# A change to a kernel

A Trainium2 kernel in raw Bass. Each change is traced through the code before it is run; then its result is given, and at the end why.

## The inputs

From the reference program:

~~~python
D_MODEL = 1024
BATCH = 1
SEQ = 256
DEPTH = 2
N_A_LAYERS = DEPTH // 2
N_B_LAYERS = DEPTH - N_A_LAYERS
N_DENSE = (DEPTH + 1) // 2
N_MOE = DEPTH // 2
CONV_K = 31
N_HEADS = 16
HEAD_DIM = D_MODEL // N_HEADS
MOBA_BLOCK = 256
MOBA_TOPK = 3
Q_CHUNK = 32
D_FF = ((8 * D_MODEL // 3 + 255) // 256) * 256
N_EXPERTS = 8
TOP_K_EXPERTS = 2
D_FF_EXPERT = 7 * D_MODEL // 2
ALPHA = (2.0 * DEPTH) ** 0.25
BETA = (8.0 * DEPTH) ** -0.25
LN_EPS = 1e-5
NEG_INF = -1e30
ADA_INIT = 0.5
DEPTH_2 = 1
CHUNK = 64
N_PREV_CHUNKS = 8
BAND = (N_PREV_CHUNKS + 1) * CHUNK
HEAD_DIM_2 = 64
N_HEADS_ATTN = 8
N_HEADS_RWKV = 8
D_ATTN = N_HEADS_ATTN * HEAD_DIM_2
D_RWKV = N_HEADS_RWKV * HEAD_DIM_2
REL_CLIP = 128
DECAY_LORA = 64
AAA_LORA = 64
MV_LORA = 32
GATE_LORA = 160
N_GROUPS = 4
EXPERTS_PER_GROUP = 8
N_EXPERTS_2 = N_GROUPS * EXPERTS_PER_GROUP
TOP_K_IN_GROUP = 2
D_EXPERT = 256
D_PLE = 256
DEEPNORM_ALPHA = (2 * DEPTH_2) ** 0.25
DEEPNORM_BETA = (8 * DEPTH_2) ** -0.25
Q0 = 0
def setup_inputs(seed=0):
    out = dict(first_inputs(seed))
    for name, value in second_inputs(seed + 1).items():
        if name != "x":
            out[name + "_2"] = value
    return out
def setup_inputs(seed=0):
    import zlib
    import numpy as np
    out = dict(_drawn_inputs(seed))
    spreads = {}
    factors = {'ada_b': 3.056,
     'conv_in_b': 4.486,
     'conv_dw_b': 4.397,
     'conv_norm_b': 5.362,
     'conv_out_b': 3.159,
     'kv_ada_b': 4.901,
     'router_b': 2.863,
     'rel_bias_2': 36.92,
     'decay_up_2': 7.658,
     'aaa_base_2': 6.919,
     'k_k_2': 54.183,
     'k_a_2': 8.0,
     'r_k_2': 3.43,
     'gn_g_2': 29.677,
     'gn_b_2': 38.956,
     'router_grp_bias_2': 8.0,
     'router_exp_bias_2': 21.713,
     'w_branch_attn_2': 2.682}
    for name, (base, spread) in spreads.items():
        noise = np.random.default_rng([zlib.crc32(name.encode()), seed]).standard_normal(out[name].shape)
        drawn = base * np.exp(spread * noise) if base else spread * noise
        out[name] = jnp.asarray(drawn.astype(out[name].dtype))
    for name, factor in factors.items():
        out[name] = (out[name] * factor).astype(out[name].dtype)
    return out
~~~

## The kernel

This version passes the check below. Parts that the changes do not touch are left out, as marked.

~~~python
import math
from contextlib import ExitStack
import concourse.bass as bass
from concourse import mybir
F32 = mybir.dt.float32
F32R = mybir.dt.float32r
I32 = mybir.dt.int32
ALU = mybir.AluOpType
ACT = mybir.ActivationFunctionType
AX = mybir.AxisListType.X
P = 128
UNIT = 2048
# ... lines 13 to 18 left out
class Tally:
# ... lines 20 to 22 left out
        self.banks, self.rot, self.occupant = {}, {}, {}
    def sem(self, name):
        if name not in self.sems:
            self.sems[name] = self.ctx.enter_context(self.nc.semaphore(name.replace(" ", "_")))
        return self.sems[name]
    def mark(self, label, sem, value):
        self.marks[label] = (sem, value)
    def at(self, label):
        if label not in self.marks and not self.known:
            return self.sem("stored"), 1
        sem, value = self.marks.get(label) or self.known[label]
        return self.sem(sem), value
class Engine:
    def __init__(self, tally, eng, name):
        self.t, self.eng, self.name = tally, eng, name
        self.stage = "start"
        self.last = None
    def tick(self, label=None):
        name = f"{self.name} {self.stage}"
        self.t.count[name] = self.t.count.get(name, 0) + 1
        self.last = (name, self.t.count[name])
        if label:
            self.t.mark(label, *self.last)
        return self.t.sem(name)
    def own(self):
        return self.t.sem(self.last[0]), self.last[1]
# ... lines 49 to 61 left out
    at, n = {}, 0
# ... lines 63 to 68 left out
        at[name] = n
        n += rows
    return at, n
def block_pair(nc, A, out, known):
    D, S = 1024, A["x"].shape[1]
    KT, TT = D // P, S // P
# ... lines 75 to 87 left out
    def add(key, w, c0, cols=256, kt=KT, split=True, r0=0):
        src = w[r0:r0 + kt * P, c0:c0 + cols].rearrange("(k p) n -> p k n", p=P)
        units.append((key, split, kt, cols, src))
# ... lines 91 to 101 left out
            add(("conv a", j), w, 256 * j)
        add(("conv g", j), w, D + 256 * j)
    ada(0, 2, 6)
    for j in range(4):
        add(("ada", 2, j), A["kv_ada_w"], 256 * j, split=False)
    for j in range(4):
        add(("conv_out", j), A["conv_out_w"][0], 256 * j)
    for j in range(4, 8):
        add(("ada", 2, j), A["kv_ada_w"], 256 * j, split=False)
    w13, w2 = A["ffn_w13"][0], A["ffn_w2"][0]
# ... lines 112 to 118 stand in the diff
    for j in range(NP):
        add(("ffn a", j), w13, 256 * j)
        add(("ffn b", j), w13, FF + 256 * j)
        if j:
            down(j - 1)
    down(NP - 1)
    ada(1, 1, 2)
    for j in range(4):
        add(("k", j), A["w_kv"], 256 * j)
    for j in range(4):
# ... lines 129 to 184 left out
    at_unit = {u[0]: n for n, u in enumerate(units)}
# ... lines 186 to 190 left out
    for u in units:
        split_before.append(split_before[-1] + u[1])
    with ExitStack() as ctx:
        T = Tally(nc, ctx, known)
        def sb(name, shape, dt=F32):
            return ctx.enter_context(nc.sbuf_tensor(name, shape, dt))
        raw_at = -(-nc.sbuf_base // 32) * 32
        ring_raw = sb("ring_raw", [P, RAW, UNIT])
        ring_hi = sb("ring_hi", [P, SPLIT, UNIT], F32R)
        ring_lo = sb("ring_lo", [P, SPLIT, UNIT], F32R)
# ... lines 201 to 207 stand in the diff
        GlF = nc.alloc_sbuf_tensor_at("GlF", [P, KT, S], F32, offset=g_at + 4 * KT * S)
        HhF = nc.alloc_sbuf_tensor_at("HhF", [P, KT, S], F32, offset=arena)
        HlF = nc.alloc_sbuf_tensor_at("HlF", [P, KT, S], F32, offset=arena + 4 * KT * S)
        tA, tB, tD, scr, tC = (sb(n, [P, KT, S]) for n in ("tA", "tB", "tD", "scr", "tC"))
        xg_hi = nc.alloc_sbuf_tensor_at("xg_hi", [P, 8, KT, P], F32R, offset=arena)
        xg_lo = nc.alloc_sbuf_tensor_at("xg_lo", [P, 8, KT, P], F32R, offset=arena + 4 * 8 * KT * P)
        cols = sb("cols", [P, KT, NROW])
        mods = sb("mods", [P, NV, KT])
        uT_at = nc.sbuf_base
        uT = sb("uT", [P, KT, PAD + S])
        psel = nc.alloc_sbuf_tensor_at("psel", [P, TT, 8 * P], F32R, offset=uT_at)
        gb = sb("gb", [P, KT])
        ident = sb("ident", [P, P])
# ... lines 221 to 224 left out
        stat = nc.alloc_sbuf_tensor_at("stat", [P, 2, S], F32, offset=mh_at)
        gg = nc.alloc_sbuf_tensor_at("gg", [P, 4, S], F32, offset=mh_at)[:, :, :]
# ... lines 227 to 235 left out
        before = sb("before", [P, P])
# ... lines 237 to 242 left out
        convd = nc.alloc_sbuf_tensor_at("convd", [P, KT, S], F32, offset=pselT_at)
        relb = nc.alloc_sbuf_tensor_at("relb", [P, HEADS2, S], F32, offset=pselT_at)
        held = {k: raw_at + 4 * UNIT * (at_unit[("w_out", k)] % RAW) for k in range(2)}
        XA2 = nc.alloc_sbuf_tensor_at("XA2", [P, HEADS2, 64], F32, offset=held[0])
        ZV2 = nc.alloc_sbuf_tensor_at("ZV2", [P, 512], F32, offset=held[0] + 4096)
        ArbT2 = nc.alloc_sbuf_tensor_at("ArbT2", [P, HEADS2, P], F32, offset=held[1])
        ArkT2 = nc.alloc_sbuf_tensor_at("ArkT2", [P, HEADS2, P], F32, offset=held[1] + 4096)
# ... lines 250 to 268 left out
        def weights(n):
            key, split, kt, c, _ = units[n]
            if split:
                s = split_before[n] % SPLIT
                return view(ring_hi, s, kt, c), view(ring_lo, s, kt, c)
            return view(ring_raw, n % RAW, kt, c), None
# ... lines 275 to 278 left out
        def take(pe, job, group="A"):
            i = T.rot.get(group, 0)
            T.rot[group] = i + 1
            b = GROUPS[group][i % len(GROUPS[group])]
            if T.occupant.get(b):
                pe.eng.wait_ge(*T.at("ev " + T.occupant[b]))
            T.occupant[b] = job
            T.banks[job] = b
            return bank[b]
        def ps(job):
            return bank[T.known.get("bank", {}).get(job, 0)]
# ... lines 290 to 348 left out
        def split_hi(act, upto):
            while nxt["act"] <= min(upto, len(units) - 1):
# ... lines 351 to 354 left out
                key, split, kt, c, _ = units[n]
# ... lines 356 to 363 left out
        def split_lo(dve, upto):
            while nxt["dve"] <= min(upto, len(units) - 1):
# ... lines 366 to 369 left out
                key, split, kt, c, _ = units[n]
# ... lines 371 to 382 left out
        def attention(pe, name, heads, Q, K, V, between=None):
# ... lines 384 to 405 left out
            def values(j):
# ... lines 407 to 410 left out
                for n in range(2):
                    h = 2 * j + n
                    mm(b[half(h)[1], 0:S], V[:, 0, 64 * h:64 * h + 64], prT[:, h % 3, 0:2 * P], start=True, stop=False,
                       skip_group_check=True)
                for n in range(2):
                    h = 2 * j + n
                    mm(b[half(h)[1], P:S], V[:, 1, 64 * h:64 * h + 64], prT[:, h % 3, 2 * P:3 * P], start=False,
                       stop=True, skip_group_check=True).then_inc(pe.tick(f"mm {name} o {h}"), 1)
# ... lines 419 to 428 left out
        def lora_pe(pe):
            mm = nc.tensor.matmul
            blk = lambda w, j, i: w[:, (2 * j + i) * P:(2 * j + i + 1) * P]
# ... lines 432 to 442 left out
        def gate_lora_pe(pe):
            mm = nc.tensor.matmul
            blk = lambda w, j, i: w[:, (2 * j + i) * P:(2 * j + i + 1) * P]
# ... lines 446 to 457 left out
        def head_sums_pe(pe, name, tile, ready):
            pe.eng.wait_ge(*T.at("head mask"))
            pe.eng.wait_ge(*T.at(ready))
# ... lines 461 to 465 left out
        def rwkv_pe(pe):
# ... lines 467 to 485 left out
            def tok(a):
                cs = slice(a * P, (a + 1) * P)
# ... lines 488 to 490 left out
            def outer(a, name, l, rr):
                cs = slice(a * P, (a + 1) * P)
# ... lines 493 to 552 left out
            def state_p(c):
# ... lines 554 to 556 left out
                for h in range(HEADS2):
                    r, i, _ = of_head(h)
# ... lines 559 to 561 left out
            def state_u(c):
                b0, _ = by_chunk(c)
# ... lines 564 to 573 left out
            def state_s(c):
                b0, _ = by_chunk(c)
# ... lines 576 to 587 left out
            def y_v(a):
# ... lines 589 to 591 left out
                for h in range(HEADS2):
                    mm(out_block(a, h), Vtok[:, a, 64 * h:64 * h + 64], ArkT[a][:, h, :], start=h < 2, stop=False,
                       skip_group_check=True)
            def y_s(c):
                _, t64 = by_chunk(c)
                a = c // 2
                pe.eng.wait_ge(*T.at(f"S {c}"))
                for h in range(HEADS2):
                    r, i, _ = of_head(h)
                    o = ps_y[a][r, i * P + 64 * (c % 2):i * P + 64 * (c % 2) + 64]
                    mm(o, Sc[r, i, :], rt_[r, i, t64], start=False, stop=False,
                       skip_group_check=True).then_inc(pe.tick(f"mm ys {c}"), 1)
            def y_u(a):
# ... lines 605 to 607 left out
                for h in range(HEADS2):
                    last = mm(out_block(a, h), U[:, 64 * h:64 * h + 64], ArbT[a][:, h, :], start=False, stop=True,
                              skip_group_check=True)
# ... lines 611 to 671 left out
        def shift_act(act):
            run = nc.scalar.activation
            act.eng.wait_ge(*T.at("mix 7"))
            run(tB[0:64, 7, :], tB[0:64, 4, :], ACT.Tanh).then_inc(act.tick("tanh w"), 1)
            run(tB[:, 5:7, :], tB[:, 5:7, :], ACT.Sigmoid).then_inc(act.tick("sigmoid g"), 1)
# ... lines 677 to 713 left out
        def rwkv_act(act):
# ... lines 715 to 761 left out
            run(gate_b[:, 0:4, :], gate_raw, ACT.Copy).then_inc(act.tick("gate raw"), 1)
# ... lines 763 to 785 left out
            act.eng.wait_ge(*T.at("gate raw"))
            for j in range(2):
                s = slice(4 * j, 4 * j + 4)
                run(gate_b[:, s, :], gate_b[:, s, :], ACT.Sigmoid).then_inc(act.tick("gate b"), 1)
# ... lines 790 to 795 left out
            for j in range(2):
                act.eng.wait_ge(*T.at(f"y out {j}"))
                s = slice(2 * j, 2 * j + 2)
                run(Hl[:, s, :], yw[:, s, :], ACT.Copy).then_inc(act.tick(f"hi wb {2 * j}"), 1)
# ... lines 800 to 808 left out
        def decay_dve(dve):
# ... lines 810 to 816 left out
            for k in range(4):
                for c in range(4):
                    cs = slice(64 * c, 64 * c + 64)
                    nc.vector.tensor_tensor_scan(uF[:, 256 * k + 64 * c:256 * k + 64 * c + 64],
                                                          ones[:, 0:64], wide[:, k, cs], 0.0, ALU.mult, ALU.add).then_inc(dve.tick(), 1)
# ... lines 822 to 868 left out
        def rwkv_dve(dve):
# ... lines 870 to 957 left out
            def y_lo(j):
                s, l = slice(2 * j, 2 * j + 2), slice(4 + 2 * j, 6 + 2 * j)
                dve.eng.wait_ge(*T.at(f"hi wb {2 * j}"))
                tt(Hl[:, l, :], yw[:, s, :], Hl[:, s, :].bitcast(F32), ALU.subtract).then_inc(dve.tick(f"lo wb {j}"), 1)
# ... lines 962 to 987 left out
        def tok_parts(m, j):
            s = (split_before[m.first] + 2) % SPLIT
            both = [ring[:, s, :].rearrange("p (a d) -> p a d", a=TT) for ring in (ring_hi, ring_lo)]
# ... lines 991 to 1000 left out
        def moe_pe(pe, m, H, counted=None):
# ... lines 1002 to 1065 left out
            def up(n, what, o):
# ... lines 1067 to 1072 left out
                wh, wl = (by_k(w) for w in halves(i))
# ... lines 1074 to 1079 left out
            def turn(n):
# ... lines 1081 to 1086 left out
                last.then_inc(pe.tick(f"mm {nm} turn {n}"), 1)
            def down(n):
# ... lines 1089 to 1097 left out
                for h, c in order:
                    i = m.unit(n, 4 + h)
                    wh, wl = (w.rearrange("p (k n) -> p k n", n=D) for w in halves(i))
                    o, ns = bank[DOWN + c][:, :], slice(512 * c, 512 * c + 512)
                    for k in range(2):
# ... lines 1103 to 1106 left out
                        last = mm(o, mh_hi[:, 2 * h + k, :], wl[:, k, ns], start=False, stop=end,
                                  skip_group_check=True)
                    if c:
                        finish(last, i, f"{nm} down {n}")
                    elif n == m.N - 1 and h:
                        last.then_inc(pe.tick(f"{nm} down half"), 1)
# ... lines 1113 to 1186 left out
        def moe_act(act, m, ahead=None, shifted=None):
# ... lines 1188 to 1193 left out
            def silu(n):
# ... lines 1195 to 1197 left out
                run(gate_act[n % 2], bank[gate_bank(n)][:, :], ACT.Silu).then_inc(act.tick(f"{nm} silu {n}"), 1)
            def turned(n):
                eng.wait_ge(*T.at(f"mm {nm} turn {n}"))
                run(mh_hi, bank[TURN][:, :].rearrange("p (k s) -> p k s", k=4), ACT.Copy)\
                    .then_inc(act.tick(f"{nm} turned_hi {n}"), 1)
            def y_hi(g):
                for c in range(2):
                    eng.wait_ge(*T.at(f"{nm} down half" if g == m.NG - 1 and c == 0 else f"{nm} down {(g + 1) * m.per - 1}"))
# ... lines 1206 to 1215 left out
            for j in range(4):
                act.eng.wait_ge(*T.at(f"mm {nm} tok {j}"))
                dst, _, src = tok_parts(m, j)
# ... lines 1219 to 1262 left out
        def moe_dve(dve, m, z, counted=None):
# ... lines 1264 to 1322 left out
            both = lambda t: t.unsqueeze(1).to_broadcast([P, TT, E])
# ... lines 1324 to 1328 left out
            tt(cum, cb[:, 0:2 * E].rearrange("p (a e) -> p a e", a=TT), both(off), ALU.add).then_inc(dve.tick(), 1)
            dve.eng.wait_ge(*dve.own())
            stt(has, cum, SLOTS - 0.5, sel[:, :, 0:E], ALU.is_lt, ALU.mult).then_inc(dve.tick(), 1)
            tt(slot, cum, both(first_slot[nm][:, :]), ALU.add).then_inc(dve.tick(), 1)
# ... lines 1333 to 1341 left out
            for hf in range(2):
                cs = slice(512 * hf, 512 * hf + 512)
                for a in range(TT):
                    ts(psel[:, a, cs], slots[:, cs], rmax[:, a, 7:8], None, ALU.is_equal).then_inc(dve.tick(), 1)
# ... lines 1346 to 1402 left out
            def hidden(n):
                eng.wait_ge(*T.at(f"{nm} silu {n}"))
                eng.wait_ge(*T.at(f"{nm} up {n} 3"))
                if n >= 2:
                    eng.wait_ge(*T.at(f"mm {nm} turn {n - 2}"))
                g, src = n // m.per, bank[value_bank(n)]
                w = 512 if m.G == 1 else 256
                for e in range(512 // w):
                    cs = slice(e * w, (e + 1) * w)
# ... lines 1412 to 1519 left out
        def rest_dve(dve, m, z, again=None):
# ... lines 1521 to 1524 left out
            with when_full(dve, m):
# ... lines 1526 to 1553 left out
                for k in range(KT):
                    z(k, tC[:, k, :]).then_inc(R("dve"), 1)
# ... lines 1556 to 1576 left out
        def conv_dve(dve, blocks, done, count=None):
            left = [(k, i) for i in range(TAPS) for k in blocks if (k, i) not in done][:count]
            for k, i in left:
# ... lines 1580 to 1582 left out
                else:
                    dve.eng.wait_ge(*done[k, i - 1])
                    ins = nc.vector.scalar_tensor_tensor(tA[:, k, :], uT[:, k, i:i + S],
# ... lines 1586 to 1611 left out
        def softmax_exp(act, name, heads, dst, between=None):
# ... lines 1613 to 1678 left out
        def _(eng):
# ... lines 1680 to 1684 left out
            def load(n):
                _, _, kt, c, src = units[n]
# ... lines 1687 to 1715 left out
            def spread():
                sp.eng.wait_ge(*T.at("m1 done"))
                sp.eng.wait_ge(*T.at("rel ready"))
# ... lines 1719 to 1777 left out
        def _(eng):
# ... lines 1779 to 1848 left out
            eng.tensor_copy(rel[:, 0:P - 1], rel[:, P - 1:P].to_broadcast([HEADS2, P - 1])).then_inc(pool.tick("rel ready"), 1)
# ... lines 1850 to 1868 left out
        def _(eng):
            pe = Engine(T, eng, "pe")
            mm = nc.tensor.matmul
            def ready(n):
                if units[n][1]:
                    pe.eng.wait_ge(T.sem("hi_done"), split_before[n] + 1)
                    pe.eng.wait_ge(T.sem("lo_done"), split_before[n] + 1)
                else:
                    landed(pe, n)
            def unit_end(ins, n, job=None):
                ins.then_inc(T.sem("unit_done"), 1)
                if job:
                    T.mark("mm " + job, "unit_done", done_at(n))
            def columns(key, job, Xh, Xl, fresh=None, group="A"):
                n = at_unit[key]
                kt, c = units[n][2], units[n][3]
                jobs = [job] if c <= 2 * P else [f"{job}.{i}" for i in range(c // (2 * P))]
                banks = [take(pe, i, group) for i in jobs]
                ready(n)
                wh, wl = weights(n)
                for blk in range(c // P):
                    o = banks[blk // 2][:, (blk % 2) * S:(blk % 2 + 1) * S]
                    for k in range(kt):
                        if fresh and blk == 0:
                            pe.eng.wait_ge(*T.at(f"hi {fresh} {k // 2 if fresh == 'convo' else k}"))
                            pe.eng.wait_ge(*T.at(f"lo {fresh} {k if fresh == 'a1 o' else k // 2}"))
                        cs = slice(blk * P, (blk + 1) * P)
                        mm(o, wh[:, k, cs], Xh[:, k, :], start=(k == 0), stop=False)
                        mm(o, wh[:, k, cs], Xl[:, k, :], start=False, stop=False)
                        last = mm(o, wl[:, k, cs], Xh[:, k, :], start=False, stop=(k == kt - 1))
                unit_end(last, n)
                for i in jobs:
                    T.mark("mm " + i, "unit_done", n + 1)
            def columns_by_block(named, Xh, Xl, fresh):
                ns = [at_unit[key] for key, _ in named]
                banks = [take(pe, job) for _, job in named]
                for k in range(KT):
                    pe.eng.wait_ge(*T.at(f"hi {fresh} {k // 2 if fresh == 'convo' else k}"))
                    pe.eng.wait_ge(*T.at(f"lo {fresh} {k // 2}"))
                    for n, b, (_, job) in zip(ns, banks, named):
                        if k == 0:
                            ready(n)
                        wh, wl = weights(n)
                        for blk in range(2):
                            o, cs = b[:, blk * S:(blk + 1) * S], slice(blk * P, (blk + 1) * P)
                            mm(o, wh[:, k, cs], Xh[:, k, :], start=(k == 0 and blk == 0), stop=False,
                               skip_group_check=True)
                            mm(o, wh[:, k, cs], Xl[:, k, :], start=False, stop=False, skip_group_check=True)
                            last = mm(o, wl[:, k, cs], Xh[:, k, :], start=False, stop=(k == KT - 1),
# ... lines 1918 to 1923 stand in the diff
                ready(n)
                wh, wl = weights(n)
                kt, c = units[n][2], units[n][3]
                for t in range(TT):
                    o = b[:, t * c:(t + 1) * c]
                    ts = slice(t * P, (t + 1) * P)
                    for k in range(kt):
                        mm(o, Xh[:, k, ts], wh[:, k, :], start=(k == 0), stop=False)
                        mm(o, Xl[:, k, ts], wh[:, k, :], start=False, stop=False)
                        last = mm(o, Xh[:, k, ts], wl[:, k, :], start=False, stop=(k == kt - 1))
                unit_end(last, n, job)
            to_turn = []
            def adaptive(l, j, turned):
                n = at_unit[("ada", l, j)]
                if j % 2 == 0:
                    take(pe, f"ada {l} {j // 2}")
                b = bank[T.banks[f"ada {l} {j // 2}"]]
                ready(n)
                w, _ = weights(n)
                for k in range(KT):
                    q = 32 * (k % 4)
                    last = mm(b[q:q + 32, (j % 2) * 256:(j % 2) * 256 + 256], cpad[:, k, :], w[:, k, :],
                              start=(k < 4), stop=(k >= 4), skip_group_check=True)
                unit_end(last, n, f"ada {l} {j // 2}" if j % 2 else None)
# ... lines 1948 to 1951 left out
            def turn_row(turned):
# ... lines 1953 to 1958 left out
                last.then_inc(pe.tick(f"mm turn {l} {p}"), 1)
            def transposes(job, pairs, group="A"):
                b = take(pe, job, group)
# ... lines 1962 to 1964 left out
            def keep_busy(n, group="A"):
# ... lines 1966 to 1968 left out
                for _ in range(n):
                    mm(bank[b][:, 0:P], ident[:, :], means[:, :], start=True, stop=True)
            pe.keep_busy = keep_busy
            def ln_stats(name, z, before=0, behind=0, order=range(KT), between=None, summed=False):
# ... lines 1973 to 1975 left out
                b = take(pe, "ln " + name)
                if summed:
                    pe.eng.wait_ge(*T.at(f"sum {name} 2"))
# ... lines 1979 to 2022 left out
            def conv_a_0(b, blk, k0):
                wh, wl = weights(at_unit["conv a", 0])
                o, cs = b[:, blk * S:(blk + 1) * S], slice(blk * P, (blk + 1) * P)
# ... lines 2026 to 2048 left out
            for what, which in conv_order:
# ... lines 2050 to 2062 left out
                for tap in (i, i + 1):
# ... lines 2064 to 2066 left out
                    for r in range(2):
                        rows = slice(64 * r, 64 * r + 64)
                        at = rows if tap == i else slice(64 - 64 * r, 128 - 64 * r)
                        last = mm((dw if tap == i else dx)[at, 0:S], diag[k, tap][rows, :], uT[rows, k, tap:tap + S],
                                  start=(i == 0), stop=(tap + 2 > last_tap(k)), skip_group_check=True)
# ... lines 2072 to 2078 left out
            for j in range(4):
                if j:
                    columns(("conv_out", j), f"out0 {j}", Gh, Gl)
                else:
                    columns_by_block([(("conv_out", 0), "out0 0")], Gh, Gl, "convo")
                    b3 = take(pe, "turn kv", "B")
                    for _ in range(2):
# ... lines 2086 to 2089 left out
            pe.stage = "ffn"
            acc = []
            late = list(range(4))
            def turned(l, p):
                if p % 2 == 0:
                    take(pe, f"turn {l} {p // 2}", "C" if p == 10 else "A")
                return bank[T.banks[f"turn {l} {p // 2}"]][:, 4 * (p % 2):4 * (p % 2) + 4]
            def ffn_down(j):
                n = at_unit[("ffn2", j)]
                if j == 0:
                    acc.extend(take(pe, f"ffn acc {i}", "D") for i in range(4))
                pe.eng.wait_ge(*T.at(f"fh {j}"))
                pe.eng.wait_ge(*T.at(f"fl {j}"))
                ready(n)
                wh, wl = weights(n)
                for cb in range(KT):
                    cs = slice(cb * P, (cb + 1) * P)
                    o = acc[cb // 2][:, (cb % 2) * S:(cb % 2 + 1) * S]
                    for k in range(2):
                        g = 2 * (j % 4) + k
                        first = j == 0 and cb % 2 == 0 and k == 0
                        end = j == NP - 1 and k == 1
                        mm(o, wh[:, k, cs], Gh[:, g, :], start=first, stop=False, skip_group_check=True)
                        mm(o, wh[:, k, cs], Gl[:, g, :], start=False, stop=False, skip_group_check=True)
# ... lines 2114 to 2134 stand in the diff
            ln_stats("ln1", tA, between=lambda: adaptive(1, 6, None))
            adaptive(1, 7, None)
            turn_row(turned)
            turn_row(turned)
            keep_busy(8)
            pe.stage = "attn"
            columns_by_block([(("k", j), f"k {j}") for j in range(2)], Hh, Hl, "kv")
            for j in range(2, 4):
                columns(("k", j), f"k {j}", Hh, Hl)
            for j in range(4):
                rows_of(("v", j), f"v {j}", Hh, Hl)
            pe.eng.wait_ge(*T.at("Gh q"))
            pe.eng.wait_ge(*T.at("Gl q"))
            for j in range(4):
                columns(("q", j), f"q {j}", Gh, Gl)
# ... lines 2150 to 2154 left out
            attention(pe, "a1", HEADS, tD, tB, tC[:, :, :].rearrange("p (a k) t -> p a (k t)", a=TT), between)
            for j in range(4):
                columns(("wo", j), f"wo {j}", Hh, Hl, None if j else "a1 o")
# ... lines 2158 to 2169 left out
            columns_by_block([(("rw", j), f"rw {j}") for j in range(2)], Hh, Hl, "b2")
            for j in range(2, 8):
                columns(("rw", j), f"rw {j}", Hh, Hl)
            for j in range(2):
                rows_of(("v2", j), f"v2 {j}", Hh, Hl)
            lora_pe(pe)
            columns(("q2", 0), "q2 0", Hh, Hl)
            gate_lora_pe(pe)
            columns(("q2", 1), "q2 1", Hh, Hl)
            head_sums_pe(pe, "ss", norms, "k squared")
            for j in range(2):
                columns(("k2", j), f"k2 {j}", Hh, Hl)
            columns(("ga", 0), "ga 0", Hh, Hl)
            head_sums_pe(pe, "rk", wide, "r k")
            for j in range(1, 4):
                columns(("ga", j), f"ga {j}", Hh, Hl)
# ... lines 2186 to 2198 left out
            pe.eng.wait_ge(*T.at("Hl mix"))
# ... lines 2200 to 2208 left out
            def projected(i):
# ... lines 2210 to 2212 left out
                wh, wl = weights(n)
                for blk in (2 * i, 2 * i + 1):
                    o, cs = b[:, (blk % 2) * S:(blk % 2 + 1) * S], slice(blk * P, (blk + 1) * P)
# ... lines 2216 to 2239 left out
        def _(eng):
# ... lines 2241 to 2267 left out
            def row_out(l, p, ahead=2):
# ... lines 2269 to 2271 left out
                if n >= 3:
                    act.eng.wait_ge(*T.at("mm turn %d %d" % pairs[n - 3]))
# ... lines 2274 to 2277 left out
            run(cpad[:, :, 0], ps("ccol")[:, 0:KT], ACT.Silu).then_inc(act.tick("ev ccol"), 1)
# ... lines 2279 to 2336 left out
            for j in range(4):
                split_hi(act, at_unit[("conv g", j)] + 2)
                act.eng.wait_ge(*T.at(f"mm conv g {j}"))
                for b in range(2):
                    k = 2 * j + b
                    run(tC[:, k, :], ps(f"conv g {j}")[:, b * S:(b + 1) * S], ACT.Sigmoid,
                                 bias=col("conv_in_b", k, 1)).then_inc(act.tick(f"ev conv g {j}"), 1)
                T.mark(f"gate {j}", *act.last)
# ... lines 2345 to 2347 left out
            for j in range(4):
                act.eng.wait_ge(*T.at(f"normed conv {j}"))
                for k in (2 * j, 2 * j + 1):
                    run(tD[:, k, :], tA[:, k, :], ACT.Silu, bias=col("conv_norm_b", k),
# ... lines 2352 to 2358 left out
            def gated(l, v, key, job, bias=None):
                for j in range(4):
                    split_hi(act, at_unit[(key, j)] + 2)
                    if key == "wo" and j == 3:
# ... lines 2363 to 2365 left out
                    for b in range(2):
                        k = 2 * j + b
                        run(tB[:, k, :], ps(f"{job} {j}")[:, b * S:(b + 1) * S], ACT.Identity,
# ... lines 2369 to 2372 left out
            split_hi(act, at_unit[("ffn b", 0)])
            ln("ln0")
            affine_hi("ffnin", "ln0", Hh, range(0, 4))
            row_out(2, 2, 0)
            affine_hi("ffnin", "ln0", Hh, range(4, 6))
            row_out(2, 3, 0)
            affine_hi("ffnin", "ln0", Hh, range(6, KT))
            act.stage = "ffn"
            late = list(range(4))
# ... lines 2382 to 2400 stand in the diff
                                row_out(1, i // 2)
            split_hi(act, at_unit[("k", 1)])
            for i in range(4):
                act.eng.wait_ge(*T.at(f"ffn down {NP - 1}"))
                act.eng.wait_ge(*T.at("mods 0 5"))
                for b in range(2):
                    k = 2 * i + b
                    run(tB[:, k, :], ps(f"ffn acc {i}")[:, b * S:(b + 1) * S], ACT.Identity,
                                 scale=mod(0, 5, k)).then_inc(act.tick(f"ev ffn acc {i}"), 1)
                T.mark(f"gated ffn {i}", *act.last)
# ... lines 2411 to 2420 left out
            for j in range(4):
# ... lines 2422 to 2425 left out
                run(tB[:, 2 * j:2 * j + 2, :], ps(f"k {j}")[:, :].rearrange("p (k t) -> p k t", k=2),
                             ACT.Copy).then_inc(act.tick(f"ev k {j}"), 1)
                T.mark(f"a1 kT {j}", *act.last)
            V = tC[:, :, :].rearrange("p (a k) t -> p a (k t)", a=TT)
# ... lines 2430 to 2485 left out
            for key, dst, sc in (("q2", Q2, 0.125), ("k2", K2, 1.0)):
                for j in range(2):
                    split_hi(act, at_unit[(key, j)] + 2)
                    act.eng.wait_ge(*T.at(f"mm {key} {j}"))
                    run(dst[:, 2 * j:2 * j + 2, :],
                                 ps(f"{key} {j}")[:, :].rearrange("p (k t) -> p k t", k=2), ACT.Copy, scale=sc).then_inc(act.tick(f"ev {key} {j}"), 1)
# ... lines 2492 to 2562 left out
        def _(eng):
# ... lines 2564 to 2639 left out
            def sum_of_blocks(name, j):
                dve.eng.wait_ge(*dve.own())
                tt(tC[:, 0:2, :], tA[:, 0:2, :] if j == 1 else tC[:, 0:2, :], tA[:, 2 * j:2 * j + 2, :], ALU.add)\
                    .then_inc(dve.tick(f"sum {name} {j}"), 1)
            def residual(name, job, key, l=None):
                for j in range(4):
# ... lines 2646 to 2650 left out
                    for k in (2 * j, 2 * j + 1):
                        stt(tA[:, k, :], xT[:, k, :], ALPHA, tB[:, k, :], ALU.mult, ALU.add).then_inc(dve.tick(f"z {name} {k}"), 1)
# ... lines 2653 to 2663 left out
            def biased(job, vectors):
                for i, (l, v) in enumerate(vectors):
                    dve.eng.wait_ge(*T.at(f"mm turn {l} {2 * v + 1}"))
                for i, (l, v) in enumerate(vectors):
                    row = ROW["ada_b"] + VEC(l, v) if l < 2 else ROW["kv_ada_b"] + v
                    tt(mods[:, VEC(l, v), :], ps(job)[:, 8 * i:8 * i + 8], cols[:, :, row], ALU.add)\
                        .then_inc(dve.tick("ev " + job), 1)
                for l, v in vectors:
                    T.mark(f"mods {l} {v}", *dve.last)
            def first_half(h):
                for v in range(2):
                    dve.eng.wait_ge(*T.at(f"mm turn 0 {2 * v + h}"))
                for v in range(2):
                    s = slice(4 * h, 4 * h + 4)
                    tt(mods[:, VEC(0, v), s], ps(f"turn first {h}")[:, 4 * v:4 * v + 4],
                       cols[:, s, ROW["ada_b"] + VEC(0, v)], ALU.add).then_inc(dve.tick(f"ev turn first {h}"), 1)
# ... lines 2680 to 2682 left out
            for j in range(4):
# ... lines 2684 to 2690 left out
                s = slice(2 * j, 2 * j + 2)
                dve.eng.wait_ge(*T.at(f"hi conv {2 * j + 1}"))
                dve.eng.wait_ge(*dve.own())
                tt(Hl[:, s, :], tD[:, s, :], Hh[:, s, :].bitcast(F32), ALU.subtract).then_inc(dve.tick(f"lo conv {j}"), 1)
                if j == 1:
                    split_lo(dve, at_unit[("conv a", 0)])
            T.mark("Hl conv", *dve.last)
            done = {}
            for j in range(4):
                split_lo(dve, at_unit[("conv g", j)] + 2)
                dve.eng.wait_ge(*T.at(f"mm conv a {j}"))
                dve.eng.wait_ge(*T.at(f"gate {j}"))
                dve.eng.wait_ge(*T.at("u padded"))
                for b in range(2):
                    k = 2 * j + b
                    stt(uT[:, k, PAD:PAD + S], ps(f"conv a {j}")[:, b * S:(b + 1) * S],
                                 col("conv_in_b", k), tC[:, k, :], ALU.add, ALU.mult).then_inc(dve.tick(f"ev conv a {j}"), 1)
# ... lines 2708 to 2714 left out
            def in_conv_norm():
                split_lo(dve, at_unit[("conv_out", 0)])
                biased("turn rest", [(0, v) for v in range(2, 6)])
            ln("conv", None, in_conv_norm)
            halves_lo("convo", Gl, tD, Gh)
            split_lo(dve, at_unit[("conv_out", 1)])
            T.mark("Gl conv", *dve.last)
            dve.eng.wait_ge(*T.at("mods 0 2"))
            tt(gb[:, :], cols[:, :, ROW["conv_out_b"]], mods[:, VEC(0, 2), :], ALU.mult).then_inc(dve.tick("gb"), 1)
            fold_in("ffnin")
            residual("ln0", "out0", "conv_out")
            ln("ln0", None, lambda: split_lo(dve, at_unit[("ffn b", 0)]), ("ffnin", tD, Hl, Hh))
            T.mark("Hl ffn", *dve.last)
            biased("turn kv", [(2, 0), (2, 1)])
            affine("ln_g", "ln_b", 0)
# ... lines 2730 to 2746 stand in the diff
                                ALU.subtract).then_inc(dve.tick(f"fl {j}"), 1)
            split_lo(dve, at_unit[("k", 1)])
            fold_in("kv")
            residual("ln1", "ffn", None)
            ln("ln1", low=("kv", tD, Hl, Hh))
            dve.stage = "attn"
            T.mark("Hl kv", *dve.last)
            biased("turn 1 1", [(1, 1)])
            dve.eng.wait_ge(*dve.own())
            fold_in("q")
            dve.eng.wait_ge(*dve.own())
            split_lo(dve, at_unit[("k", 2)])
            affine_lo("q", tB, Gl, Gh, range(0, 3))
            split_lo(dve, at_unit[("k", 3)])
            affine_lo("q", tB, Gl, Gh, range(3, 4))
# ... lines 2762 to 2764 left out
            for key in ("k", "v", "q"):
                for j in range(4):
                    split_lo(dve, at_unit[(key, j)] + (2 if key == "q" and j == 3 else 2))
            def between(i):
                if i >= 5 and (i - 5) % 4 == 0 and i <= 13:
                    v = 2 + (i - 5) // 4
                    biased(f"turn 1 {v}", [(1, v)])
                if i == 18:
                    split_lo(dve, at_unit[("wo", 0)])
            softmax_rest(dve, "a1", HEADS, lambda h, c0, w: (alibi[:, c0:c0 + w], 2.0 ** (-8.0 * (h + 1) / HEADS)), Hl, Hh, between)
            T.mark("Hl wo", *dve.last)
# ... lines 2776 to 2792 left out
            moe_dve(dve, m1, z_of_m1, lambda: biased("turn 1 5", [(1, 5)]))
# ... lines 2794 to 2796 left out
            ln("ln4", low=("b2", xT, Hl, Hh))
            T.mark("Hl b2", *dve.last)
# ... lines 2799 to 2801 left out
            for j in range(8):
# ... lines 2803 to 2810 left out
                for i in range(w):
                    blk = 2 * j + i
# ... lines 2813 to 2848 left out
            dve.eng.wait_ge(*T.at("gate a"))
# ... lines 2850 to 2857 left out
            dve.eng.wait_ge(*T.at("gate b"))
            for j in range(2):
                split_lo(dve, at_unit[("wb", j)] + 2)
                for i in range(2):
# ... lines 2862 to 2866 left out
                    tt(tC[:, k:k + 2, :], tC[:, k:k + 2, :], MA[:, k:k + 2, :], ALU.add).then_inc(dve.tick(f"f mix {2 * j + i}"), 1)
# ... lines 2868 to 2894 left out
            for j in range(4):
                split_lo(dve, at_unit[("pg", j)] + 2)
                dve.eng.wait_ge(*T.at(f"gate p {j}"))
# ... lines 2898 to 2902 left out
                for k in (2 * j, 2 * j + 1):
                    stt(tA[:, k, :], xT[:, k, :], ALPHA2, tB[:, k, :], ALU.mult, ALU.add).then_inc(dve.tick(f"z ln7 {k}"), 1)
# ... lines 2905 to 2915 left out
def kernel(**inputs):
# ... lines 2917 to 2928 left out
    _, known = program({})
    nc, _ = program(known)
    r = _run(nc, [arrays], core_ids=[0])
    return r.results[0]["out_0"]
~~~

## The check

Each version is built for the chip and then run in the instruction-level simulator with its race detector on. The run must end, and the outputs must be finite and agree with the reference within bounds. A version can fail by a data race, a semaphore race, a deadlock, NaN or inf, wrong values, a read of memory that it has not written, or a refusal by the build. The simulator fills memory that was never written with NaN and refuses most reads of bytes that still belong to an earlier tile.

## Change 1, to the kernel above

~~~diff
--- before.py
+++ after.py
@@ -112,7 +112,7 @@
     late = [("ada", 1, j) for j in range(4)]
     def down(j):
         add(("ffn2", j), w2, 0, D, 2, r0=256 * j)
-        for _ in range(3):
+        for _ in range(4):
             if late:
                 key = late.pop(0)
                 add(key, A["ada_w"][1], 256 * key[2], split=False)
@@ -201,7 +201,8 @@
         bank = [ctx.enter_context(nc.psum_tensor(f"bank{i}", [P, 512], F32)) for i in range(8)]
         xT = sb("xT", [P, KT, S])
         arena = nc.sbuf_base
-        Hh, Hl = sb("Hh", [P, KT, S], F32R), sb("Hl", [P, KT, S], F32R)
+        Hboth = sb("Hboth", [P, 2, KT, S], F32R)
+        Hh, Hl = Hboth[:, 0, :, :], Hboth[:, 1, :, :]
         g_at = nc.sbuf_base
         Gh, Gl = sb("Gh", [P, KT, S], F32R), sb("Gl", [P, KT, S], F32R)
         GhF = nc.alloc_sbuf_tensor_at("GhF", [P, KT, S], F32, offset=g_at)
@@ -1918,6 +1919,21 @@
                                       skip_group_check=True)
                         if k == KT - 1:
                             unit_end(last, n, job)
+            def stacked(key, job):
+                n = at_unit[key]
+                banks = [take(pe, f"{job}.{blk}") for blk in range(2)]
+                ready(n)
+                wh, wl = weights(n)
+                for blk in range(2):
+                    o, cs = banks[blk], slice(blk * P, (blk + 1) * P)
+                    both = o[:, :].rearrange("p (i t) -> p i t", i=2)
+                    for k in range(KT):
+                        mm(both, wh[:, k, cs], Hboth[:, :, k, :], start=(k == 0), stop=False, skip_group_check=True)
+                        last = mm(o[:, 0:S], wl[:, k, cs], Hh[:, k, :], start=False, stop=(k == KT - 1),
+                                  skip_group_check=True)
+                    if blk == 0:
+                        last.then_inc(pe.tick(f"mm {job}.0"), 1)
+                unit_end(last, n, f"{job}.1")
             def rows_of(key, job, Xh, Xl):
                 n = at_unit[key]
                 b = take(pe, job)
@@ -2114,21 +2130,23 @@
                         last = mm(o, wl[:, k, cs], Gh[:, g, :], start=False, stop=end, skip_group_check=True)
                 unit_end(last, n)
                 T.mark(f"ffn down {j}", "unit_done", n + 1)
-                for _ in range(3):
+                for _ in range(4):
                     if late:
                         adaptive(1, late.pop(0), turned)
                         if not late:
                             turn_row(turned)
             for j in range(NP):
                 if j:
-                    columns(("ffn a", j), f"ffn a {j}", Hh, Hl)
+                    stacked(("ffn a", j), f"ffn a {j}")
                 else:
                     columns_by_block([(("ffn a", 0), "ffn a 0")], Hh, Hl, "ffnin")
                     for _ in range(2):
                         turn_row(lambda l, p: b3[:, 4 * p:4 * p + 4])
-                columns(("ffn b", j), f"ffn b {j}", Hh, Hl)
                 if j:
+                    stacked(("ffn b", j), f"ffn b {j}")
                     ffn_down(j - 1)
+                else:
+                    columns(("ffn b", j), f"ffn b {j}", Hh, Hl)
             ffn_down(NP - 1)
             adaptive(1, 4, None)
             adaptive(1, 5, None)
@@ -2382,19 +2400,22 @@
             for j in range(NP + 1):
                 if j < NP:
                     split_hi(act, at_unit[("ffn b", j)] + 2)
-                    act.eng.wait_ge(*T.at(f"mm ffn a {j}"))
-                    if j >= 4:
-                        act.eng.wait_ge(*T.at(f"fh {j - 4}"))
-                        act.eng.wait_ge(*T.at(f"fl {j - 4}"))
-                    run(tB[:, 2 * (j % 4):2 * (j % 4) + 2, :],
-                                 ps(f"ffn a {j}")[:, :].rearrange("p (k t) -> p k t", k=2), ACT.Silu).then_inc(act.tick(f"ev ffn a {j}"), 1)
+                    g = 2 * (j % 4)
+                    if j:
+                        act.eng.wait_ge(*T.at(f"sum ffn a {j}"))
+                        run(tB[:, g:g + 2, :], tB[:, g:g + 2, :], ACT.Silu).then_inc(act.tick(f"gate ffn {j}"), 1)
+                    else:
+                        act.eng.wait_ge(*T.at(f"mm ffn a {j}"))
+                        run(tB[:, g:g + 2, :], ps(f"ffn a {j}")[:, :].rearrange("p (k t) -> p k t", k=2), ACT.Silu)\
+                            .then_inc(act.tick(f"ev ffn a {j}"), 1)
+                        T.mark(f"gate ffn {j}", *act.last)
                     act.eng.wait_ge(*T.at(f"f ffn {j}"))
                     if j >= 4:
                         act.eng.wait_ge(*T.at(f"ffn down {j - 4}"))
                     g = 2 * (j % 4)
                     run(Gh[:, g:g + 2, :], tC[:, g:g + 2, :], ACT.Copy).then_inc(act.tick(f"fh {j}"), 1)
                 if j:
-                    for _ in range(3):
+                    for _ in range(4):
                         if late:
                             i = late.pop(0)
                             if i % 2:
@@ -2730,17 +2751,31 @@
             dve.stage = "ffn"
             for j in range(NP + 1):
                 if j < NP:
+                    if j == 2:
+                        biased("turn 1 0", [(1, 0)])
                     split_lo(dve, at_unit[("ffn b", j)] + 2)
-                    if j == 3:
-                        biased("turn 1 0", [(1, 0)])
-                    dve.eng.wait_ge(*T.at(f"mm ffn b {j}"))
-                    dve.eng.wait_ge(*T.at(f"ev ffn a {j}"))
-                    if j >= 4:
-                        dve.eng.wait_ge(*T.at(f"fh {j - 4}"))
-                        dve.eng.wait_ge(*T.at(f"ffn down {j - 4}"))
                     g = 2 * (j % 4)
-                    tt(tC[:, g:g + 2, :], tB[:, g:g + 2, :],
-                                ps(f"ffn b {j}")[:, :].rearrange("p (k t) -> p k t", k=2), ALU.mult).then_inc(dve.tick(f"ev ffn b {j}"), 1)
+                    def sums(job, dst):
+                        for i in range(2):
+                            b = ps(f"{job}.{i}")
+                            dve.eng.wait_ge(*T.at(f"mm {job}.{i}"))
+                            nc.vector.tensor_copy(dst[:, g + i, :], b[:, 0:S]).then_inc(dve.tick(), 1)
+                            dve.eng.wait_ge(*dve.own())
+                            tt(dst[:, g + i, :], dst[:, g + i, :], b[:, S:2 * S], ALU.add)\
+                                .then_inc(dve.tick(f"ev {job}.{i}"), 1)
+                            T.mark(f"sum {job}", *dve.last)
+                    if j:
+                        sums(f"ffn a {j}", tB)
+                        sums(f"ffn b {j}", tC)
+                        dve.eng.wait_ge(*T.at(f"gate ffn {j}"))
+                        dve.eng.wait_ge(*dve.own())
+                        tt(tC[:, g:g + 2, :], tB[:, g:g + 2, :], tC[:, g:g + 2, :], ALU.mult).then_inc(dve.tick(), 1)
+                    else:
+                        dve.eng.wait_ge(*T.at(f"mm ffn b {j}"))
+                        dve.eng.wait_ge(*T.at(f"gate ffn {j}"))
+                        tt(tC[:, g:g + 2, :], tB[:, g:g + 2, :],
+                           ps(f"ffn b {j}")[:, :].rearrange("p (k t) -> p k t", k=2), ALU.mult)\
+                            .then_inc(dve.tick(f"ev ffn b {j}"), 1)
                     T.mark(f"f ffn {j}", *dve.last)
                     dve.eng.wait_ge(*T.at(f"fh {j}"))
                     tt(Gl[:, g:g + 2, :], tC[:, g:g + 2, :], Gh[:, g:g + 2, :].bitcast(F32),
~~~

### Trace

1. The diff, hunk by hunk.
   - `down(j)` queues up to four `ada` units after each `ffn2` unit instead of three.
   - `Hh` and `Hl` become views of one tensor `Hboth`, `[P, 2, KT, S]` F32R.
   - A new `stacked` takes two banks, `{job}.0` and `{job}.1`, and streams 512 columns.
   - The PE loop uses `stacked` for j >= 1 and runs up to four `adaptive` calls per `ffn_down`, while any are left.
   - ACT now applies Silu in place in `tB` for j >= 1, and its waits on `fh`/`fl` j-4 go.
   - DVE moves `biased("turn 1 0")` to the top of j = 2, adds `sums` into `tB` and `tC`, and loses its waits on `fh` and `ffn down` j-4.

2. Does the new tensor move any alias? With KT = 8 and S = 256, each half is 8192 bytes. `Hboth[:, 0]` starts at `arena` and `Hboth[:, 1]` at `arena + 4*KT*S`, which is where `HhF` and `HlF` point. The total stays 16384 bytes, so `g_at` and everything after it stay put.

3. Operands of `stacked`. `Hboth[:, :, k, :]` is `[128, 2, 256]`: the partition is dim 0, and the later dims step inside the row. `both` is `[128, 2, 256]` over one 2 KiB bank, with 512 fp32 columns out. That meets the one-bank limit the Trainium skill gives in its PSUM page. The stationary slice has 128 columns. These operands are legal.

4. Accumulation. At k = 0 the `wh` matmul has `start=True` over all 512 columns; the next seven add. Each `wl` matmul has `start=False` on columns 0:256, whose bits are already set. Thus half 0 holds wh·Hh + wl·Hh and half 1 holds wh·Hl, the same three products as before. Is the missing `stop` on columns 256:512 harmful? The Trainium skill says `last_mm` has no effect. `values` in attention likewise never stops columns 0:P of its output, with the same `skip_group_check=True`, and that version passes the check, simulator included.

5. Names of banks and marks. `stacked` makes jobs `ffn a 1.0` and `ffn a 1.1`. `mm ffn a 1.0` comes from `pe.tick`, and `mm ffn a 1.1` from `unit_end`. DVE waits on exactly these, and ticks `ev ffn a 1.0` and `ev ffn a 1.1`, the labels `take` waits for. The same holds for `ffn b`. For j = 0 the old names stay, with `ev ffn a 0` on ACT also marked as `gate ffn 0`. `sum ffn a j` is marked twice, and the second mark, i = 1, stands in `known` when ACT is traced on the second pass. DVE finishes in queue order, so i = 0 is covered.

6. `sums` at j = 1 (g = 2): `tensor_copy` writes `tB[:, 2, :]`, then `wait_ge(*dve.own())`, then the add reads it and one PSUM operand. VectorE allows one PSUM tensor input. DVE may read bank .0 while PE fills bank .1; these are different banks provided group A rotates over at least two. `columns_by_block` takes two jobs together for `k`, which needs that as well.

7. Gate and product. ACT waits for `sum ffn a 1`, then applies Silu in place. DVE waits for `gate ffn 1` and for its own last `tC` sum before the product, and `f ffn 1` marks that product. The subtraction into `Gl` follows `fh 1`, which ACT issues after `f ffn 1`, so its read of `tC` is ordered too.

8. Removed waits, at j = 4 and j = 10.
   - `tB` slot reuse: ACT's gate at j-4 precedes the DVE product through `gate ffn`, and that product precedes the new DVE writes through DVE's own wait for `fh` in that earlier trip, since ACT issues that copy after waiting for `f ffn`.
   - `tC` reuse: ACT's copy at j-4 is closed by DVE's own `wait_ge(*T.at(f"fh {j}"))` in that earlier trip.
   - `Gl` reuse against PE's `ffn_down(j - 4)`: DVE no longer waits directly. ACT does, with `act.eng.wait_ge(*T.at(f"ffn down {j - 4}"))` before `fh j`, and DVE waits for `fh j` before writing `Gl`. The chain is complete.
   - After trip 10, ACT reuses `tB` only after `ffn down 10`, which follows `fl 10`.

9. Unit order. The list becomes ffn a 0, ffn b 0, ffn a 1, ffn b 1, ffn2 0, ada 0 to 3, ffn a 2, ffn b 2. PE executes that order: at j = 1 it does both stacked jobs, `ffn_down(0)`, then four adaptive units. ACT pops the same four at j = 1 and calls `row_out(1, 0)` and `row_out(1, 1)`. The `unit_done` thresholds stay matched.

10. Could `biased` at j = 2 hang? It waits for `mm turn 1 1`. PE reaches that in `ffn_down(0)`, needing `fh 0`, `fl 0`, the `ffn2 0` split and ACT's rows. DVE's `split_lo(ffn b 1 + 2)` at j = 1 reaches ada 0, hence covers `ffn2 0`. ACT's rows come after `fh 1`, which needs DVE through `sum ffn a 1` and `f ffn 1`. If `row_out` splits two units past ada 3, it reaches ffn b 2; that load needs an older raw slot, which for two or more slots is at latest ada 3, freed by PE. Moving `biased` ahead of `split_lo` lets a later `take` of the turn bank proceed. The bodies of `row_out` and `turn_row` are left out.

11. Could `split_lo` at a middle j wait on PE while PE waits on DVE? It runs to ffn a j+1, whose ring slot belongs to an earlier unit. With SPLIT of three or more that is ffn a j or older, and the banks for it come from trip j-1. With SPLIT of two it would be ffn b j, which four banks serve from trip j-1, but three would not. `GROUPS` and `SPLIT` are left out. `ffn acc` holds four banks, so A has at most four here. The printed lines show no cycle.

12. Later rotation: ten trips add two takes each, 20 in all. With four banks the rotation afterwards is unchanged; otherwise `take` still guards each bank by its occupant.

13. Weighing. No ordering gap was found, and the arithmetic is the same sum. The riskiest access is the `Gl` write at j >= 4 without its own wait on `ffn down`; ACT's wait before `fh j` closes it. What remains is a hang through unseen bank and ring sizes. The forecast is a pass.

Verdict before the run: it passes the check (chance of passing: 83 in 100).

### Result

The version passed the check. It also gave the right result on a Trainium2 chip.

## Why change 1 passed

A near version read memory that it had not written, or went out of bounds:

~~~text
RuntimeError: Attempt to read data for sbuf tensor Hboth_51 (id: 16) accessed memory that's potentially conflicting with
  - Hh (line 196, 
~~~

From that version to this one:

~~~diff
--- before.py
+++ after.py
@@ -202,10 +202,10 @@
         xT = sb("xT", [P, KT, S])
         arena = nc.sbuf_base
-        Hh, Hl = sb("Hh", [P, KT, S], F32R), sb("Hl", [P, KT, S], F32R)
+        Hboth = sb("Hboth", [P, 2, KT, S], F32R)
+        Hh, Hl = Hboth[:, 0, :, :], Hboth[:, 1, :, :]
         g_at = nc.sbuf_base
         Gh, Gl = sb("Gh", [P, KT, S], F32R), sb("Gl", [P, KT, S], F32R)
         GhF = nc.alloc_sbuf_tensor_at("GhF", [P, KT, S], F32, offset=g_at)
         GlF = nc.alloc_sbuf_tensor_at("GlF", [P, KT, S], F32, offset=g_at + 4 * KT * S)
-        Hboth = nc.alloc_sbuf_tensor_at("Hboth", [P, 2, KT, S], F32R, offset=arena)
         HhF = nc.alloc_sbuf_tensor_at("HhF", [P, KT, S], F32, offset=arena)
         HlF = nc.alloc_sbuf_tensor_at("HlF", [P, KT, S], F32, offset=arena + 4 * KT * S)
@@ -2752,7 +2752,7 @@
             for j in range(NP + 1):
                 if j < NP:
+                    if j == 2:
+                        biased("turn 1 0", [(1, 0)])
                     split_lo(dve, at_unit[("ffn b", j)] + 2)
-                    if j == 3:
-                        biased("turn 1 0", [(1, 0)])
                     g = 2 * (j % 4)
                     def sums(job, dst):
~~~

The easiest place to break was the new operand `Hboth[:, :, k, :]` in `stacked`. It reads both halves with one access, while the values are written through the names `Hh` and `Hl`.

What keeps it right is `Hboth = sb("Hboth", [P, 2, KT, S], F32R)` with `Hh, Hl = Hboth[:, 0, :, :], Hboth[:, 1, :, :]`. There is one tensor, so a write to `Hh` is a write to `Hboth`.

The near version kept `Hh` and `Hl` as two `sb` tensors and laid `Hboth` over them with `alloc_sbuf_tensor_at(..., offset=arena)`. The addresses match: each half is 4·8·256 = 8192 bytes per partition. The simulator nevertheless refused the read of `Hboth_51` as potentially conflicting with `Hh`, because those bytes still belonged to `Hh`. The message and the check's stated rule decide this.

The near diff also moves `biased("turn 1 0", [(1, 0)])`. The message says nothing of that move, and its separate effect was not run. On a chip the overlay would likely read the same bytes (not run).

The arithmetic holds as well: `stacked` sums the same three products, and DVE adds the two halves of each bank.

The trace in hindsight. The forecast was right. Steps 3 to 8 carried it: legal operands, the same sums, and complete wait chains, with `Gl` reuse closed through `ffn down {j - 4}` on ACT and then `fh {j}` on DVE.

Step 2 recounted 8192 bytes per half and 16384 in all correctly, but asked only whether addresses move. It did not ask under which tensor the bytes read as `Hboth` were written, which is where the near version failed. Step 1 noted the views without drawing that point.

Steps 10 to 12 rested on left-out lines: `GROUPS`, `SPLIT`, and the bodies of `row_out` and `turn_row`. Step 11's "A has at most four here" also assumes that the groups share no bank. The result settles the doubt of a hang for the sizes used.

To carry over. When a change adds a wider operand over existing SBUF buffers, check that the bytes are written through that same tensor or views of it; a second tensor allocated at the same offset can be refused by the simulator even when every address agrees.
